# A change to a kernel

A Trainium2 kernel in raw Bass. Each change is traced through the code before it is run; then its result is given, and at the end why.

## The inputs

From the reference program:

~~~python
D_MODEL = 1024
BATCH = 1
SEQ = 256
DEPTH = 1
DEC_BATCH = 8
DEC_SEQ = 8
PAST_LEN = 1024
PAGE_SIZE = 128
HEAD_DIM = 64
N_FOX_HEADS = 8
N_MOBA_HEADS = 8
FOX_WIDTH = N_FOX_HEADS * HEAD_DIM
MOBA_WIDTH = N_MOBA_HEADS * HEAD_DIM
IN_WIDTH = 3 * FOX_WIDTH + N_FOX_HEADS + 3 * MOBA_WIDTH
FOX_QBLOCK = 128
MOBA_BLOCK = 256
MOBA_TOPK = 3
MOBA_QCHUNK = 16
T5_BUCKETS = 32
T5_MAX_DIST = 128
N_GROUPS = 4
EXPERTS_PER_GROUP = 8
N_EXPERTS = N_GROUPS * EXPERTS_PER_GROUP
TOPK_IN_GROUP = 2
D_EXPERT = D_MODEL // 4
MOE_ROW_BLOCK = 128
RMS_EPS = 1e-6
kernel_name = 'hymba_fox_moba_hmoe_decode_step'
~~~

The reference program's inputs, by name, type and shape:

~~~text
x_prompt: float32 [1, 256, 1024]
x_sample: float32 [8, 8, 1024]
cache_fox_k: float32 [1, 80, 128, 8, 64]
cache_fox_v: float32 [1, 80, 128, 8, 64]
cache_fox_logf: float32 [1, 80, 128, 8]
cache_moba_k: float32 [1, 80, 128, 8, 64]
cache_moba_v: float32 [1, 80, 128, 8, 64]
page_table: int32 [8, 8]
c_prompt: float32 [1, 1024]
c_sample: float32 [8, 1024]
w_ada: float32 [1, 1024, 6144]
b_ada: float32 [1, 6144]
g_attn: float32 [1, 1024]
w_in: float32 [1, 1024, 3080]
b_forget: float32 [1, 8]
g_out_fox: float32 [1, 512]
g_out_moba: float32 [1, 512]
t5_bias: float32 [32, 8]
w_out: float32 [1, 1024, 1024]
g_ffn: float32 [1, 1024]
w_router_group: float32 [1, 1024, 4]
b_router_group: float32 [1, 4]
w_router_expert: float32 [1, 1024, 32]
b_router_expert: float32 [1, 32]
w1: float32 [1, 32, 1024, 256]
w3: float32 [1, 32, 1024, 256]
w2: float32 [1, 32, 256, 1024]
g_final: float32 [1024]
~~~

## The kernel

This version passes the check below. Parts that the changes do not touch are left out, as marked.

~~~python
from contextlib import ExitStack
import numpy as np
import concourse.bass as bass
from concourse import mybir
F32 = mybir.dt.float32
I32 = mybir.dt.int32
U32 = mybir.dt.uint32
ALU = mybir.AluOpType
ACT = mybir.ActivationFunctionType
AX = mybir.AxisListType
P = 128
D = 1024
KC = D // P
NP = 256
NB = 8
NQ = 8
NS = NB * NQ
NT = NP + NS
TILES = [(0, P), (P, P), (2 * P, NS)]
# ... lines 20 to 29 left out
NE = NG * EPG
DE = 256
FC = DE // P
BLK = 64
ASSIGN = 2 * NT
SORTED = ASSIGN + BLK
MAXOV = (ASSIGN - 1) // BLK
BUCKETS = 32
# ... lines 38 to 49 left out
NLATE = P
# ... lines 51 to 54 left out
def make_constants():
    c = np.zeros((P, NCONST + NEARLY + NLATE), np.float32)
    k, m = np.arange(P)[:, None], np.arange(P)[None, :]
    def put(name, v):
        a, b = CONST[name]
        c[:, a:b] = v
    put("ident", k == m)
    put("ones", 1.0)
    put("suf_lo", (k // 32 == m // 32) & (k > m))
    put("suf_page", k // 32 > m // 32)
    head, group, query = 2 * (m // 32) + m // 8 % 2, m // 16 % 2, m % 8
    put("pick", np.where(k < 64, (group == 0) & (k % 8 == head), (group == 1) & (k % 64 == 8 * head + query)))
    put("pick_own", (k < 64) & (k % 8 == query))
    seq = np.arange(NB)[None, :]
    put("of_seq", (k >= 64) | (k // 8 == seq))
    put("of_seq_own", (k < 64) & (k // 8 == seq))
    put("moba_neg", np.where(k // 16 % 2 == 1, NEG, 0.0))
    put("causal", np.where(np.arange(2 * P)[None, :] <= P + k, 0.0, NEG))
    j, q = np.arange(P)[:, None], np.arange(NS)[None, :]
    put("own_mask", np.where((j // NQ == q // NQ) & (q <= j), 0.0, NEG))
    put("neg_prefix", np.where((j // NQ == q // NQ) & (j <= q), -1.0, 0.0))
    put("before", k < m)
    put("block_no", np.array([[1, 2, 3, 4]]))
    put("iota32", np.arange(NE)[None, :])
    put("iota_ov", np.arange(MAXOV)[None, :])
    put("lane", k % 32)
    put("row_no", k % BLK)
# ... lines 82 to 88 stand in the diff
    half = BUCKETS // 2
    large = half + (np.log(np.maximum(dist, 1).astype(np.float32) / half) / np.float32(np.log(P / half))
                    * half).astype(np.int32)
    bucket = np.where(dist < half, dist, np.minimum(large, BUCKETS - 1))
# ... lines 93 to 96 left out
def trunk_kernel(nc, ins, outs):
# ... lines 98 to 105 left out
    scr_h = nc.dram_tensor("scr_h", (NT, D), F32).ap()
    scr_g = nc.dram_tensor("scr_g", (NSEQ, D), F32).ap()
    scr_y = nc.dram_tensor("scr_y", (ASSIGN + MAXOV * BLK, D), F32).ap()
    y_halves = scr_y[0:ASSIGN, :].rearrange("r (h n) -> (r h) n", h=2)
    with ExitStack() as ctx:
# ... lines 111 to 114 left out
        RS = 3
        SLOT = 8 * D
# ... lines 117 to 119 left out
        slot = [ring[:, i * SLOT:(i + 1) * SLOT] for i in range(RS)]
        eplace = [3, 2, 1, 0]
        eslot = [ring[:, i * ESLOT:(i + 1) * ESLOT] for i in eplace]
        work = sb("work", [P, 19456])
# ... lines 124 to 138 left out
        def const(name, rows=P):
            a, b = CONST[name]
            return cst[0:rows, a:b] if a < NCONST else early[0:rows, a - NCONST:b - NCONST]
# ... lines 142 to 157 left out
        def region(a, n):
            return work[:, a:a + n]
# ... lines 160 to 197 left out
        y_st = region(14848, D).rearrange("p (a n) -> p a n", a=2)
# ... lines 199 to 202 left out
        y_a = region(0, 3 * D).rearrange("p (t d) -> p t d", t=3)
        y_b3 = [region(3072, D), region(4096, D), region(17408, D)]
        small = sb("small", [P, 640])
# ... lines 206 to 214 left out
        rt = sb("rt", [P, 254])
# ... lines 216 to 228 left out
        wt = rt[:, 174:180].rearrange("p (a t) -> p a t", a=2)
        ids = rt[:, 180:186].rearrange("p (a t) -> p a t", a=2)
        poss = rt[:, 192:198].rearrange("p (a t) -> p a t", a=2)
        ss_f = rt[:, 198:201]
        ei8 = sb("ei8", [P, 3, 8], U32)
        posu = sb("posu", [P, 6], U32)
        y_row = sb("y_row", [P, NE], U32)
        row_tok = sb("row_tok", [P, ASSIGN // P], U32)
        NJ = ASSIGN // P
# ... lines 238 to 241 left out
        back_no = region(17264, NLATE)
        whole = region(17248, 6)
        frac = region(17254, 6)
        sel_e = small[:, 108:204].rearrange("p (t n) -> p t n", t=3)
        A = region(16064, 192).rearrange("p (a t n) -> p a t n", a=2, t=3)
        Asum = small[:, 204:300].rearrange("p (t n) -> p t n", t=3)
        rank = small[:, 300:396].rearrange("p (t n) -> p t n", t=3)
        tmp6 = region(15872, 192).rearrange("p (i n) -> p i n", i=6)
        tmp3 = small[:, 396:492].rearrange("p (t n) -> p t n", t=3)
        place_m = small[:, 492:588].rearrange("p (t n) -> p t n", t=3)
        cnt = p_half[:, 0:32]
        start = p_half[:, 32:64]
        extra = p_half[:, 64:96]
        ovb = p_half[:, 96:128]
        rowf = p_half[:, 128:160]
        ov_off = p_half[:, 160:192]
# ... lines 258 to 265 stand in the diff
        mr_s = [rstd[:, NP:], region(18176, NS)]
        e_sig = region(17408, DE).rearrange("p (a n) -> p a n", a=2)
# ... lines 268 to 273 stand in the diff
        assert MAXOV == 9
        ps = [ctx.enter_context(nc.psum_tensor(f"ps{i}", [P, 512], F32)) for i in range(8)]
        ring_in = [sem(f"ring_in{i}") for i in range(RS)]
        k_in = [sem(f"k_in{g}") for g in range(2)]
# ... lines 278 to 281 left out
        out_mm = sem("out_mm")
        table_in, cst_in, c_in, par_in, x_in, small_in = [sem(n) for n in (
            "table_in", "cst_in", "c_in", "par_in", "x_in", "small_in")]
        head_in = sem("head_in")
        y_in = [sem(f"y_in{t}") for t in range(3)]
        names = """fin_x fin_scaled v_row pool_set page_in c_exp ada_half ada_row mod_tp head_tp head_ev x_tp
# ... lines 288 to 293 left out
            lg_ready sel_rdy rank_mm tabs slot idx_mm idx h_out htok_tp htok_ev g2_tp g2_ev sort_tp
            sorted_a sorted_v h_mm h_exp hid hid_tp hid_t y_ev_a y_ev_v y_dma0 y_dma1 ov_in ov_hx ov_h ov_exp
            ov_hid zero_dma fin_sq fin_sqrt fin_v fin_out r_a""".split()
        S = {n: sem(n) for n in names}
# ... lines 298 to 302 left out
        FIRST = HELD + 1
# ... lines 304 to 310 left out
        PROJ = ([(True, 2, j * P, j) for j in range(8)]
# ... lines 312 to 314 left out
        def proj_evac(r):
            transposed, _, _, d = PROJ[r]
# ... lines 317 to 339 left out
        OUT_ROUNDS = ([(m, 0, NP) for m in range(4)] + [(m, 0, NT) for m in range(4, KC)]
# ... lines 341 to 344 left out
        def _(sp):
            sp.dma_start(c_row[0:1, :], c_prompt).then_inc(c_in, 16)
            sp.dma_start(c_row[1:NSEQ, :], c_sample).then_inc(c_in, 16)
# ... lines 348 to 399 left out
            sp.wait_ge(S["sort_tp"], 2 * (ASSIGN // P))
# ... lines 401 to 407 left out
            def load_w2_dyn(e, k, inc):
                if W2_PARTS[k] == 1:
                    sp.dma_start(w2_of[k], expert_at(w2, e, "o (k p) n -> p (o k) n")).then_inc(inc, 16)
                else:
                    for f in range(FC):
                        sp.dma_start(w2_rows[k][f], w2[0, bass.ds(e, 1), f * P:(f + 1) * P, :]
# ... lines 414 to 417 left out
            with sp.Fori(0, (NE - HELD - 2) // HELD) as turn:
                for k in range(HELD):
# ... lines 420 to 423 left out
                    sp.wait_ge(out_mm, turn * HELD + k + 1)
                    load_w2_dyn(e - 2, k, w2_in[k])
            for e in (NE - 2, NE - 1):
                sp.wait_ge(out_mm, e - HELD + 1)
                load_w2(e, place(e)[0])
            sp.wait_ge(out_mm, 26 + 1)
            sp.wait_ge(c_in, 48)
            sp.dma_start(g_prompt, scr_g[0:1, :].partition_broadcast(P).rearrange("p o n -> p (o n)")
                         ).then_inc(par_in, 16)
            sp.dma_start(g_sample[0:NS, :], bass.AP(scr_g.tensor, D, [[D, NB], [0, NQ], [1, D]])
# ... lines 434 to 440 stand in the diff
                    e = sp.value_load(ov_i[0:1, bass.ds(i + MAXOV, 1)], min_val=0, max_val=NE - 1)
# ... lines 442 to 447 stand in the diff
        @block.gpsimd
        def _(pool):
            nc.gpsimd.memset(page_no[:], 0).then_inc(S["pool_set"], 1)
            zeros = work[0:BLK, 9216:9216 + D]
            nc.gpsimd.memset(zeros, 0.0).then_inc(S["pool_set"], 1)
# ... lines 453 to 459 left out
            pool.wait_ge(S["pool_set"], 1)
# ... lines 461 to 467 left out
            pool.indirect_dma_start(logf_pages, None, cache_fox_logf[0].rearrange("r t h -> r (t h)"),
                                    bass.IndirectOffsetOnAxis(page_no[:, 0:1], 0)).then_inc(S["logf_in"], 16)
# ... lines 470 to 478 left out
            pool.wait_ge(S["pool_set"], 2)
            pool.dma_start(scr_y[ASSIGN:, :].rearrange("(j p) d -> p j d", p=BLK),
                           zeros.unsqueeze(1).broadcast_to([BLK, MAXOV, D])).then_inc(S["zero_dma"], 16)
# ... lines 482 to 508 left out
            def load_values(p):
# ... lines 510 to 513 left out
                for g in range(2):
                    load_rows(cache_v[g], slot[1 + p % 2][:, 4096 * g:4096 * g + 4096], p, v_in[p % 2])
# ... lines 516 to 526 left out
            pool.dma_start(back_no, consts[:, NCONST + NEARLY:]).then_inc(small_in, 16)
            for t, (t0, n) in enumerate(TILES):
                pool.wait_ge(S["htok_ev"], 6 + 2 * t)
                pool.dma_start(scr_h[t0:t0 + n, :], h_tok[0:n, t, :]).then_inc(S["h_out"], 16)
            pool.wait_ge(S["idx"], 1)
            pool.wait_ge(S["h_out"], 16 * 3)
            for j in range(NJ):
                pool.indirect_dma_start(h_rows[:, j, :], None, scr_h, bass.IndirectOffsetOnAxis(row_tok[:, j:j + 1], 0)
                                        ).then_inc(rows_in[j][0], 16)
            pool.wait_ge(S["sorted_a"], ASSIGN // P)
            pool.wait_ge(S["sorted_v"], ASSIGN // P)
            pool.wait_ge(S["tabs"], 1)
            def block_columns(e, par, first=False):
                r = pool.value_load(start_i[0:1, bass.ds(e, 1)], min_val=0, max_val=ASSIGN)
                if not first:
                    pool.wait_ge(S["h_mm"], e - 1)
                nc.gpsimd.tensor_copy(h_cur[:, par], h_sort[:, :, bass.ds(r, BLK)]).then_inc(S["hx"], 1)
# ... lines 544 to 572 stand in the diff
            act.dma_start(x_tok[0:NS, 2, :], x_sample.rearrange("b i d -> (b i) d")).then_inc(x_in, 16)
            at = 0
            for v, n in ((b_ada, 48), (g_attn, 8), (g_ffn, 8), (g_out_fox, 4), (g_out_moba, 4)):
                act.dma_start(par_row[at:at + n, :], v[0].rearrange("(a p) -> a p", p=P)).then_inc(par_in, 16)
# ... lines 577 to 579 left out
            for k in range(0, KC, 2):
                act.wait_ge(S["x_tp"], k + 1)
                nc.scalar.copy(xT[:, k, :], ps[k % 4][:, 0:NT]).then_inc(S["x_ev_a"], 1)
# ... lines 583 to 587 left out
            def ada_evac(m):
# ... lines 589 to 591 left out
                nc.scalar.copy(ada_row[m % 2], ps[6 + m % 2][:, 0:256]).then_inc(S["ada_row"], 1)
# ... lines 593 to 597 left out
            def proj_round(r):
                act.wait_ge(S["proj_mm"], r + 1)
                if r == SAMPLE_VALUES[0]:
                    (d0, s0), (d1, s1) = sample_values(r)
                    nc.scalar.copy(d0, s0)
                    nc.scalar.copy(d1, s1).then_inc(S["proj_a"], 1)
# ... lines 604 to 664 left out
            def prompt_turned(n):
# ... lines 666 to 668 left out
                nc.scalar.copy(pr_pt[:, n % 2, :], ps[4 + n % 2][:, 0:384]).then_inc(S["pr_pt"], 1)
# ... lines 670 to 675 left out
            for p in range(9):
# ... lines 677 to 682 left out
                if p == 5:
                    set_queries(1)
                    nc.scalar.copy(k_own[:, 0:PC, :], qkT[:, PC:2 * PC, NP:])
                    nc.scalar.copy(k_own[:, PC:, :], qkT[:, 3 * PC:4 * PC, NP:]).then_inc(S["q_set"], 1)
            def pick(p):
                nc.scalar.activation(pick_b[p % 2], const("pick"), ACT.Copy, scale=const("of_seq")[:, p:p + 1])
                nc.scalar.activation(pick_own_b[p % 2], const("pick_own", NS), ACT.Copy,
                                     scale=const("of_seq_own", NS)[:, p:p + 1]).then_inc(S["pick_set"], 1)
            def turned_keys(p, j0, j1):
                for j in range(j0, j1, 2):
                    act.wait_ge(S["kt_tp"], 16 * p + j + 1)
                    dst, src = key_evac(p, j)
                    nc.scalar.copy(dst, src).then_inc(S["kt_a"], 1)
# ... lines 696 to 705 left out
            def pair_turned(p):
# ... lines 707 to 711 left out
                nc.scalar.copy(p_own, ps[4][0:NS, 0:P]).then_inc(S["p_ev"], 1)
# ... lines 713 to 748 left out
            for r, (k, t0, t1) in enumerate(OUT_ROUNDS):
                act.wait_ge(S["wo_done"], r + 1)
                nc.scalar.activation(sq[:, k, t0:t1], xT[:, k, t0:t1], ACT.Square).then_inc(S["sq2"], 1)
# ... lines 752 to 761 left out
            for r in range(12):
                act.wait_ge(S["htok_tp"], r + 1)
                dst, src = tok_evac(r)
                nc.scalar.copy(dst, src).then_inc(S["htok_ev"], 1)
# ... lines 766 to 770 left out
            for hf in range(2):
                nc.scalar.copy(g2_row[:, 512 * hf:512 * hf + 512], ps[hf][0:NSEQ, :]).then_inc(S["g2_ev"], 1)
            act.wait_ge(S["g2_ev"], 2)
            act.dma_start(scr_g, g2_row).then_inc(c_in, 16)
# ... lines 775 to 778 left out
            def block_exp(e, par, hidden_full, done):
                act.wait_ge(hidden_full, e + 1)
                nc.scalar.activation(e_sig[:, par, :], ps[par][:, 0:P], ACT.Exp, scale=-1.0).then_inc(done, 1)
            def block_turned(e, par):
                act.wait_ge(S["hid_tp"], e + 1)
                nc.scalar.copy(hid_t[:, par, :, :], ps[6][:, 0:P].rearrange("p (f t) -> p f t", f=FC)
                               ).then_inc(S["hid_t"], 1)
            def block_y_act(par, before, done):
                act.wait_ge(out_mm, done)
                if before is not None:
                    act.wait_ge(S[f"y_dma{par}"], before * 16)
                nc.scalar.copy(y_st[0:BLK, par, :], ps[2 + par][0:BLK, :]).then_inc(S["y_ev_a"], 1)
            def store_overflow(i):
                act.wait_ge(S["y_ev_a"], i + NE + 1)
                act.wait_ge(S["y_ev_v"], i + NE + 1)
                for hf in range(2):
                    act.dma_start(scr_y[bass.ds(i * BLK + ASSIGN, BLK), 512 * hf:512 * hf + 512],
                                  y_st[BLK * hf:BLK * hf + BLK, 0, :]).then_inc(S["y_dma0"], 16)
            block_exp(0, 0, S["h_mm"], S["h_exp"])
            def act_step(e):
                block_exp(e, e % 2, S["h_mm"], S["h_exp"])
                block_turned(e - 1, (e - 1) % 2)
                if e >= 2:
                    block_y_act(e % 2, e // 2 - 1 if e >= 4 else None, e - 1)
            for e in range(1, FIRST):
                act_step(e)
            with act.Fori(0, TURNS) as turn:
                for k in range(HELD):
                    e = turn * HELD + FIRST + k
                    par = (FIRST + k) % 2
                    block_exp(e, par, S["h_mm"], S["h_exp"])
                    block_turned(e - 1, 1 - par)
                    block_y_act(par, turn * (HELD // 2) + (FIRST + k) // 2 - 1, e - 1)
            for e in range(LAST, NE):
# ... lines 813 to 819 stand in the diff
                    block_exp(i, 0, S["ov_h"], S["ov_exp"])
                    block_turned(i + NE, 0)
                    act.wait_ge(S["y_dma0"], i * 32 + 16 * (NE // 2))
                    act.wait_ge(out_mm, i + NE + 1)
                    nc.scalar.copy(y_st[0:BLK, 0, :], ps[2][0:BLK, :]).then_inc(S["y_ev_a"], 1)
                    store_overflow(i)
            def final_scale(t):
                n = TILES[t][1]
                act.wait_ge(y_in[t], 32)
                nc.scalar.activation(y_a[0:n, t, :], y_a[0:n, t, :], ACT.Copy, scale=wt[0:n, 0, t:t + 1]
                                     ).then_inc(S["fin_scaled"], 1)
            def final_root(t):
                n = TILES[t][1]
                ss = ss_f[0:n, t:t + 1]
                act.wait_ge(S["fin_x"], t + 1)
                nc.scalar.activation(y_b3[t][0:n, :], x_tok2[0:n, t, :], ACT.Square, accum_out=ss
# ... lines 836 to 841 stand in the diff
                    final_root(t - 1)
            final_root(2)
            act.wait_ge(S["fin_v"], 2)
# ... lines 845 to 852 left out
        def _(v):
            chain = [0]
            def link(ins):
                chain[0] += 1
                ins.then_inc(S["vl"], 1)
                v.wait_ge(S["vl"], chain[0])
            tt, ts, stt = nc.vector.tensor_tensor, nc.vector.tensor_scalar, nc.vector.scalar_tensor_tensor
# ... lines 860 to 862 left out
            link(ts(c_sig, c_sig, 1.0, None, ALU.add))
# ... lines 864 to 866 left out
            bias_rows = work[0:H, 17408:17408 + WROW]
            nc.vector.memset(bias_rows, NEG).then_inc(S["t5_ev"], 1)
            for k in range(1, KC, 2):
                v.wait_ge(S["x_tp"], k + 1)
                nc.vector.tensor_copy(xT[:, k, :], ps[k % 4][:, 0:NT]).then_inc(S["x_ev_v"], 1)
# ... lines 872 to 874 left out
            def inv_rms(dst, src, n):
                ts(dst, src, 1.0 / n, EPS, ALU.mult, ALU.add).then_inc(S["var_done"], 1)
# ... lines 877 to 905 left out
            for k in range(KC):
                a, b = [modT[:, m * KC + k, 0:1] for m in (MOD_SCALE1, MOD_SHIFT1)]
                ts(hT[:, k, 0:NP], hT[:, k, 0:NP], a, b, ALU.mult, ALU.add).then_inc(S["h_done"], 1)
            v.wait_ge(cst_in, 16)
            v.wait_ge(table_in, 16)
            for a in range(4):
                rows = slice(32 * a, 32 * a + 32)
                ts(v_row[rows, :], tables[rows, :].rearrange("p (g a) -> p g a", a=4)[:, :, a], float(PAGE // 4),
                   const("lane")[rows, :], ALU.mult, ALU.add).then_inc(S["v_row"], 1)
            def proj_round(r):
# ... lines 916 to 922 left out
                ts(dst, src, scale, None, ALU.mult).then_inc(S["proj_v"], 1)
# ... lines 924 to 931 left out
            nc.vector.tensor_copy(lfT[:, NT // 2:], ps[4][32:32 + H, 0:NT // 2]).then_inc(S["fg_v"], 1)
            v.wait_ge(S["fg_v"], 1)
            link(ts(lfT[:], lfT[:], bfg[:, 0:1], None, ALU.add))
            stt(az, lfT[:], -1.0, lfT[:], ALU.mult, ALU.max).then_inc(S["fg_v"], 1)
# ... lines 936 to 940 left out
            ts(ez, ez, 1.0, None, ALU.add).then_inc(S["fg_v"], 1)
# ... lines 942 to 1018 left out
            def prompt_max(n):
# ... lines 1020 to 1030 left out
                ts(pr_m[:, n % 4, :], pr_m[:, n % 4, :], -1.0, None, ALU.mult).then_inc(S["pr_max"], 1)
            def prompt_norm(n):
# ... lines 1033 to 1035 left out
                ts(pr_p[n % 4][1], pr_p[n % 4][1], pr_l[:, n % 4, 1:2], None, ALU.mult).then_inc(S["pr_norm"], 1)
# ... lines 1037 to 1060 left out
            def pair_bias(p):
# ... lines 1062 to 1078 left out
                ts(bias5, pen5, top1, None, ALU.subtract).then_inc(S["bias_set"], 1)
# ... lines 1080 to 1085 left out
            def pair_scaled(p):
# ... lines 1087 to 1089 left out
                ts(o_nat, ps[3][:, 0:2 * P], inv1, None, ALU.mult).then_inc(S["o_set"], 1)
# ... lines 1091 to 1100 left out
            for p in range(NB):
# ... lines 1102 to 1116 left out
                if p < 2:
                    v.wait_ge(S["ossq"], p + 1)
                    ts(mr_p[p], ps[5][:, 0:NP], 1.0 / W, EPS, ALU.mult, ALU.add).then_inc(S["var_done"], 1)
                pair_scaled(p)
            pair_output(NB - 1)
            for g in range(2):
                v.wait_ge(S["ossq_s"], g + 1)
                ts(mr_s[g], ps[g][:, 0:NS], 1.0 / W, EPS, ALU.mult, ALU.add).then_inc(S["var_done"], 1)
# ... lines 1125 to 1133 left out
            def out_round(r):
                m, t0, t1 = OUT_ROUNDS[r]
# ... lines 1136 to 1155 left out
            ts(rstd[:, 0:NP], ps[0][:, 0:NP], 1.0 / D, EPS, ALU.mult, ALU.add).then_inc(S["var_done"], 1)
# ... lines 1157 to 1164 left out
            ts(rstd[:, NP:], ps[1][:, 0:NS], 1.0 / D, EPS, ALU.mult, ALU.add).then_inc(S["var_done"], 1)
# ... lines 1166 to 1188 left out
            tt(tex.unsqueeze(2), em8[:, :, 1:2], em8[:, :, 0:1], ALU.subtract).then_inc(S["lg_ready"], 1)
            link(nc.vector.tensor_copy(ids, ei8[:, :, 0:2].rearrange("p t a -> p a t")))
            link(tt(A.rearrange("p a t n -> p (a t) n"), const("iota32").unsqueeze(1).broadcast_to([P, 6, NE]),
                    ids.rearrange("p a t -> p (a t)").unsqueeze(2).broadcast_to([P, 6, NE]), ALU.is_equal))
            link(nc.vector.memset(A[NS:, :, 2, :], 0.0))
            tt(Asum, A[:, 0], A[:, 1], ALU.add).then_inc(S["sel_rdy"], 1)
# ... lines 1195 to 1197 left out
            link(tt(start, start, ps[2][:, 96:128], ALU.subtract))
            link(tt(place_m, rank_ps, start.unsqueeze(1).broadcast_to([P, 3, NE]), ALU.add))
            link(stt(tmp6.rearrange("p (a t) n -> p a t n", a=2), A, 1.0 / P,
                     place_m.unsqueeze(1).broadcast_to([P, 2, 3, NE]), ALU.mult, ALU.mult))
            link(nc.vector.tensor_reduce(frac, tmp6, AX.X, ALU.add))
            link(tt(past, frac.unsqueeze(2).broadcast_to([P, 6, NJ + 1]),
                    const("iota32")[:, 0:NJ + 1].unsqueeze(1).broadcast_to([P, 6, NJ + 1]), ALU.is_ge))
            link(nc.vector.tensor_reduce(whole, past, AX.X, ALU.add))
            link(tt(in_tile, past[:, :, 0:NJ], past[:, :, 1:NJ + 1], ALU.subtract))
            link(tt(frac, frac, whole, ALU.subtract))
            v.wait_ge(small_in, 16 * 7)
            tt(tok_in.rearrange("p (a t) j -> p a t j", a=2), in_tile.rearrange("p (a t) j -> p a t j", a=2),
               const("tok_no").unsqueeze(1).unsqueeze(3).broadcast_to([P, 2, 3, NJ]), ALU.mult)
            tt(at_col, back_no.unsqueeze(1).broadcast_to([P, 6, P]),
               frac.unsqueeze(2).broadcast_to([P, 6, P]), ALU.is_equal).then_inc(S["slot"], 1)
            link(nc.vector.tensor_copy(rank, rank_ps))
            link(nc.vector.tensor_copy(cnt, ps[2][:, 96:128]))
            v.wait_ge(S["idx_mm"], 1)
            nc.vector.tensor_copy(row_tok[:], ps[3][:, 0:NJ]).then_inc(S["idx"], 1)
            link(ts(extra, cnt, float(BLK), None, ALU.is_gt))
            for m in range(2, NT // BLK):
                link(stt(extra, cnt, float(BLK * m), extra, ALU.is_gt, ALU.add))
            link(nc.vector.tensor_tensor_scan(ovb, ones32, extra, 0.0, ALU.mult, ALU.add))
# ... lines 1221 to 1231 stand in the diff
            link(tt(tmp3, tmp3, ov_off.unsqueeze(1).broadcast_to([P, 3, NE]), ALU.mult))
            link(tt(place_m, tmp3, rank, ALU.add))
            link(tt(place_m, place_m, start.unsqueeze(1).broadcast_to([P, 3, NE]), ALU.add))
# ... lines 1235 to 1241 stand in the diff
            link(tt(wt[:, 1, :], wt[:, 1, :], gsum, ALU.mult))
            link(nc.vector.reciprocal(wt[:, 0, :], wt[:, 1, :]))
            link(tt(wt[:, 1, :], wt[:, 0, :], tex, ALU.mult))
            for j in range(NJ):
                v.wait_ge(S["sort_tp"], 2 * j + 2)
# ... lines 1247 to 1266 stand in the diff
                steps = [lambda: ts(s, s, 1.0, None, ALU.add), lambda: nc.vector.reciprocal(s, s),
                         lambda: tt(s, s, a, ALU.mult), lambda: tt(hid[:, par, :], s, b, ALU.mult)]
                for i, st in enumerate(steps):
                    if i:
                        v.wait_ge(hid_sig, e * 4 + i)
                    st().then_inc(hid_sig, 1)
            def block_y(par, before, done):
                v.wait_ge(out_mm, done)
                if before is not None:
                    v.wait_ge(S[f"y_dma{par}"], before * 16)
                nc.vector.tensor_copy(y_st[BLK:, par, :], ps[2 + par][BLK:, :]).then_inc(S["y_ev_v"], 1)
            def dve_step(e):
                hidden(e, e % 2, S["h_exp"], S["hid"])
                if e >= 2:
# ... lines 1281 to 1286 stand in the diff
                    hidden(e, (FIRST + k) % 2, S["h_exp"], S["hid"])
                    block_y((FIRST + k) % 2, turn * (HELD // 2) + (FIRST + k) // 2 - 1, e - 1)
# ... lines 1289 to 1295 stand in the diff
                    v.wait_ge(S["ov_h"], i + 1)
                    hidden(i, 0, S["ov_exp"], S["ov_hid"])
                    v.wait_ge(out_mm, i + NE + 1)
                    v.wait_ge(S["y_dma0"], i * 32 + 16 * (NE // 2))
                    nc.vector.tensor_copy(y_st[BLK:, 0, :], ps[2][BLK:, :]).then_inc(S["y_ev_v"], 1)
            v.wait_ge(par_in, 16 * 8)
            def final_sum(t):
                n = TILES[t][1]
                a, b, x = y_a[0:n, t, :], y_b3[t][0:n, :], x_tok2[0:n, t, :]
                v.wait_ge(S["fin_scaled"], t + 1)
                link(stt(a, b, wt[0:n, 1, t:t + 1], a, ALU.mult, ALU.add))
                link(tt(a, a, g_of[t][0:n, :], ALU.mult))
                tt(x, x, a, ALU.add).then_inc(S["fin_x"], 1)
            def final_norm(t):
                n = TILES[t][1]
# ... lines 1311 to 1314 left out
                stt(x, x, ss_f[0:n, t:t + 1], gfin[0:n, :], ALU.mult, ALU.mult).then_inc(S["fin_v"], 1)
# ... lines 1316 to 1321 left out
        def _(pe):
            mm, tp = nc.tensor.matmul, nc.tensor.transpose
            pe.wait_ge(cst_in, 16)
            pe.wait_ge(c_in, 32)
# ... lines 1326 to 1374 left out
            tp(ps[5][:, 0:72], par_row, const("ident", 72)[:, 0:72]).then_inc(S["head_tp"], 1)
# ... lines 1376 to 1382 left out
            def forget_gate():
# ... lines 1384 to 1389 left out
                mm(ps[7][0:H, 0:REV + FWD], t5[:], dist_oh, start=True, stop=True).then_inc(S["t5_mm"], 1)
            def key_rows(r):
                g, t = r // 3, r % 3
                t0, n = TILES[t]
# ... lines 1394 to 1440 left out
            def proj_round(r):
# ... lines 1442 to 1448 left out
                for k in range(KC):
# ... lines 1450 to 1459 left out
                    else:
                        t0, n = TILES[d[1]]
# ... lines 1462 to 1618 left out
            mm(ps[2][:, 64:68], pick_b[0], tab_sum, start=True, stop=True).then_inc(S["cb_mm"], 1)
# ... lines 1620 to 1638 left out
            def out_round(r):
                m, t0, t1 = OUT_ROUNDS[r]
# ... lines 1641 to 1669 left out
            def tok_turn(r):
                which, t, hf = TOK_ROUNDS[r]
                src = (xT, hT)[which]
                t0, n = TILES[t]
                if r >= 4:
                    pe.wait_ge(S["htok_ev"], r - 3)
                for c in range(4):
                    last = tp(ps[4 + r % 4][0:n, c * P:(c + 1) * P], src[:, 4 * hf + c, t0:t0 + n], ident)
# ... lines 1678 to 1681 left out
            for k in range(KC):
                pe.wait_ge(S["h2_prompt"], k + 1)
                for t, (t0, n) in enumerate(TILES[0:2]):
                    mm(ps[1 + t][0:n, 0:36], hT[:, k, t0:t0 + n], wr[:, k, :], start=(k == 0), stop=(k == KC - 1))
            pe.wait_ge(S["h2_normed"], KC + 1)
            for k in range(KC):
                last = mm(ps[3][0:NS, 0:36], hT[:, k, NP:], wr[:, k, :], start=(k == 0), stop=(k == KC - 1))
# ... lines 1689 to 1692 left out
            mm(ps[2][:, 0:96], const("before"), Asum, start=True, stop=False)
            mm(ps[2][:, 32:96], ones, Asum[:, 0:2, :], start=False, stop=False)
            mm(ps[2][:, 64:96], ones, Asum[:, 0, :], start=False, stop=True)
            for t in range(3):
                last = mm(ps[2][:, 96:128], ones, Asum[:, t, :], start=(t == 0), stop=(t == 2))
# ... lines 1698 to 1700 left out
                last = tp(ps[k // 4][0:NSEQ, k % 4 * P:(k % 4 + 1) * P], gate2[:, k, :], ident)
            last.then_inc(S["g2_tp"], 1)
            pe.wait_ge(S["g2_ev"], 2)
            pe.wait_ge(S["slot"], 1)
# ... lines 1705 to 1710 stand in the diff
                    pe.wait_ge(S["sorted_a"], j - 1)
                    pe.wait_ge(S["sorted_v"], j - 1)
                for hf in range(2):
                    for k in range(4):
# ... lines 1715 to 1717 left out
            def block_hidden(k, par, done):
                w = w13_of[k]
                for c in range(KC):
                    for f in range(FC):
                        o = ps[par][BLK * f:BLK * f + BLK, 0:DE].rearrange("t (a n) -> t a n", a=2)
                        last = mm(o, h_cur[:, par, c, :], w[:, c, f], start=(c == 0), stop=(c == KC - 1))
                last.then_inc(done, 1)
            def block_turn(par):
                tp(ps[6][:, 0:P], hid[:, par, :], ident).then_inc(S["hid_tp"], 1)
            def block_out(k, par, freed):
                for f in range(FC):
                    for hf in range(2):
                        last = mm(ps[2 + par][BLK * hf:BLK * hf + BLK, :], hid_t[:, par, f, :],
                                  w2_rows[k][f][:, 512 * hf:512 * hf + 512], start=(f == 0), stop=(f == FC - 1))
                last.then_inc(freed, 1)
            def step_hidden(e, par, k, used):
# ... lines 1734 to 1737 left out
                block_hidden(k, par, S["h_mm"])
            def step_out(e, par, k, used):
                pe.wait_ge(S["hid_t"], e + 1)
                pe.wait_ge(w2_in[k], used * 16 * W2_PARTS[k])
                if not (isinstance(e, int) and e < 2):
                    pe.wait_ge(S["y_ev_a"], e - 1)
                    pe.wait_ge(S["y_ev_v"], e - 1)
                block_out(k, par, out_mm)
            def step_turn(e, par):
                pe.wait_ge(S["hid"], e * 4 + 4)
                if not (isinstance(e, int) and e < 1):
                    pe.wait_ge(S["hid_t"], e)
                block_turn(par)
            def pe_step(e):
                step_hidden(e, e % 2, *place(e))
                step_turn(e - 1, (e - 1) % 2)
# ... lines 1754 to 1758 left out
            with pe.Fori(0, TURNS) as turn:
                for k in range(HELD):
                    e = turn * HELD + FIRST + k
                    par = (FIRST + k) % 2
                    step_hidden(e, par, *place_in_turn(turn, k))
                    step_turn(e - 1, 1 - par)
# ... lines 1765 to 1772 stand in the diff
            nov = pe.value_load(nov_i[0:1, 0:1], min_val=0, max_val=MAXOV)
            with pe.If(nov > 0):
                with pe.Fori(0, nov) as i:
                    pe.wait_ge(S["ov_in"], i * 48 + 48)
# ... lines 1777 to 1781 left out
                    pe.wait_ge(S["y_ev_a"], i + NE)
                    pe.wait_ge(S["y_ev_v"], i + NE)
                    block_out(0, 0, out_mm)
# ... lines 1785 to 1792 left out
def kernel(**inputs):
# ... lines 1794 to 1800 left out
    outs = [nc.dram_tensor(f"out_{i}", s, F32, kind="ExternalOutput").ap() for i, s in enumerate(_OUTS)]
# ... lines 1802 to 1804 left out
~~~

## The check

Each version is built for the chip and then run in the instruction-level simulator with its race detector on. The run must end, and the outputs must be finite and agree with the reference within bounds. A version can fail by a data race, a semaphore race, a deadlock, NaN or inf, wrong values, a read of memory that it has not written, or a refusal by the build. The simulator fills memory that was never written with NaN and refuses most reads of bytes that still belong to an earlier tile.

## Change 1, to the kernel above

~~~diff
--- before.py
+++ after.py
@@ -82,7 +82,7 @@
     tok = P * np.arange(3)[None, :] + k
     put("tok_no", np.where(tok < NT, tok, 0))
     put("back_no", (m - P) / P)
-    put("row_half", 2 * (k % BLK) + k // BLK)
+    put("row_half", k // BLK)
     return c
 def make_distance_onehot():
     dist = np.concatenate([REV - 1 - np.arange(REV), np.arange(FWD)])
@@ -258,8 +258,12 @@
         ones32 = p_half[:, 192:224]
         ov_hi = rt[0:1, 202:234]
         ov_tab = rt[0:1, 234:252].rearrange("p (a n) -> p a n", a=2)
-        ov_a = work[0:1, 14848:14848 + MAXOV * NE].rearrange("p (j n) -> p j n", j=MAXOV)
-        ov_b = work[0:1, 14848 + MAXOV * NE:14848 + 2 * MAXOV * NE].rearrange("p (j n) -> p j n", j=MAXOV)
+        ov_a = small[0:1, 0:MAXOV * NE].rearrange("p (j n) -> p j n", j=MAXOV)
+        ov_b = small[0:1, MAXOV * NE:2 * MAXOV * NE].rearrange("p (j n) -> p j n", j=MAXOV)
+        ranks = rt[:, 42:48]
+        at_rank = region(16384, 6 * BLK).rearrange("p (i m) -> p i m", i=6)
+        row_val = region(16768, 192).rearrange("p (a t n) -> p a t n", a=2, t=3)
+        y_last = region(15872, 512)
         sq_early = [region(17408, NP), region(17408 + NP, NP), small[:, 0:NP], small[:, NP:2 * NP]]
         root_load = small[:, 639:640]
         mr_p = [rstd[:, 0:NP], region(17920, NP)]
@@ -268,6 +272,7 @@
         hid = region(17408 + DE, DE).rearrange("p (a n) -> p a n", a=2)
         hid_t = region(17920, 2 * FC * BLK).rearrange("p (a f t) -> p a f t", a=2, f=FC)
         eps_col = rt[:, 253:254]
+        ov_mark = rt[:, 252:253]
         start_i = sb("start_i", [1, NE], I32)
         ov_i = sb("ov_i", [1, 2 * MAXOV], I32)
         nov_i = sb("nov_i", [1, 1], I32)
@@ -434,7 +439,7 @@
                          ).then_inc(par_in, 16)
             sp.dma_start(gfin, g_final.rearrange("(o d) -> o d", o=1).partition_broadcast(P)
                          .rearrange("p o n -> p (o n)")).then_inc(par_in, 16)
-            sp.wait_ge(S["tabs"], 2)
+            sp.wait_ge(S["tabs"], 3)
             nov = sp.value_load(nov_i[0:1, 0:1], min_val=0, max_val=MAXOV)
             with sp.If(nov > 0):
                 with sp.Fori(0, nov) as i:
@@ -442,6 +447,12 @@
                     sp.wait_ge(out_mm, i + NE)
                     load_w13_dyn(e, 0, S["ov_in"])
                     load_w2_dyn(e, 0, S["ov_in"])
+            sp.wait_ge(S["pool_set"], 3)
+            for par in range(2):
+                sp.wait_ge(S[f"y_dma{par}"], 16 * NE // 2)
+            for t, (t0, n) in enumerate(TILES):
+                sp.dma_start(y_a[0:n, t, :], scr_y[t0:t0 + n, :]).then_inc(y_in[t], 16)
+                sp.dma_start(y_b3[t][0:n, :], scr_y[NT + t0:NT + t0 + n, :]).then_inc(y_in[t], 16)
             sp.wait_ge(S["out_fox"], 16 * 8)
             sp.wait_ge(S["out_moba"], 16 * 6)
             sp.wait_ge(S["fin_out"], 16 * 3)
@@ -544,29 +555,39 @@
             def store_block(e):
                 pool.wait_ge(S["y_ev_a"], e + 1)
                 pool.wait_ge(S["y_ev_v"], e + 1)
-                pool.indirect_dma_start(y_halves, bass.IndirectOffsetOnAxis(y_row[:, e:e + 1], 0), y_st[:, e % 2, :],
+                pool.indirect_dma_start(y_halves, bass.IndirectOffsetOnAxis(y_row[:, e:e + 1], 0),
+                                        y_last if e == NE - 1 else y_st[:, e % 2, :],
                                         None, bounds_check=2 * ASSIGN - 1, oob_is_err=False
                                         ).then_inc(S[f"y_dma{e % 2}"], 16)
             for e in range(NE):
                 block_columns(e, e % 2, e < 2)
+                if e == 4:
+                    pool.wait_ge(S["tabs"], 2)
                 if e >= 4:
                     store_block(e - 4)
             for e in range(NE - 4, NE):
                 store_block(e)
-            for par in range(2):
-                pool.wait_ge(S[f"y_dma{par}"], 16 * NE // 2)
-            pool.wait_ge(S["tabs"], 2)
+            pool.wait_ge(S["tabs"], 3)
             nov = pool.value_load(nov_i[0:1, 0:1], min_val=0, max_val=MAXOV)
             with pool.If(nov > 0):
+                for par in range(2):
+                    pool.wait_ge(S[f"y_dma{par}"], 16 * NE // 2)
                 with pool.Fori(0, nov) as i:
                     r = pool.value_load(ov_i[0:1, bass.ds(i, 1)], min_val=0, max_val=ASSIGN)
                     nc.gpsimd.tensor_copy(h_cur[:, 0], h_sort[:, :, bass.ds(r, BLK)]).then_inc(S["ov_hx"], 1)
                     pool.wait_ge(S["y_dma0"], i * 32 + 16 * (NE // 2) + 32)
-            for t, (_, n) in enumerate(TILES):
-                for a, y in enumerate((y_a[0:n, t, :], y_b3[t][0:n, :])):
-                    pool.indirect_dma_start(y, None, scr_y,
-                                            bass.IndirectOffsetOnAxis(posu[0:n, 3 * a + t:3 * a + t + 1], 0)
-                                            ).then_inc(y_in[t], 16)
+                nc.gpsimd.memset(ov_mark, 0.0).then_inc(S["pool_set"], 1)
+                for t, (_, n) in enumerate(TILES):
+                    pool.wait_ge(y_in[t], 32)
+                    for a, y in enumerate((y_a[0:n, t, :], y_b3[t][0:n, :])):
+                        pool.indirect_dma_start(y, None, scr_y,
+                                                bass.IndirectOffsetOnAxis(posu[0:n, 3 * a + t:3 * a + t + 1], 0),
+                                                bounds_check=ASSIGN + MAXOV * BLK - 1, oob_is_err=False
+                                                ).then_inc(y_in[t], 16)
+                for t in range(3):
+                    pool.wait_ge(y_in[t], 64)
+            nc.gpsimd.memset(ov_mark, 0.0).then_inc(S["pool_set"], 1)
+            nc.gpsimd.memset(ov_mark, 0.0).then_inc(S["slot"], 1)
         @block.scalar
         def _(act):
             act.dma_start(x_tok[:, 0:2, :], x_prompt[0].rearrange("(t p) d -> p t d", p=P)).then_inc(x_in, 16)
@@ -813,7 +834,8 @@
                 act_step(e)
             block_turned(NE - 1, 1)
             block_y_act(0, NE // 2 - 1, NE - 1)
-            block_y_act(1, NE // 2 - 1, NE)
+            act.wait_ge(out_mm, NE)
+            nc.scalar.copy(y_last[0:BLK, :], ps[3][0:BLK, :]).then_inc(S["y_ev_a"], 1)
             nov = act.value_load(nov_i[0:1, 0:1], min_val=0, max_val=MAXOV)
             with act.If(nov > 0):
                 with act.Fori(0, nov) as i:
@@ -836,6 +858,7 @@
                                      ).then_inc(S["fin_sq"], 1)
                 act.wait_ge(S["fin_sq"], t + 1)
                 nc.scalar.activation(ss, ss, ACT.Sqrt, scale=1.0 / D, bias=eps_col[0:n, :]).then_inc(S["fin_sqrt"], 1)
+            act.wait_ge(S["slot"], 3)
             for t in range(3):
                 final_scale(t)
                 if t:
@@ -1221,11 +1244,16 @@
             link(nc.vector.tensor_copy(ov_hi, ovb[0:1, :]))
             link(tt(ovb, ovb, extra, ALU.subtract))
             link(nc.vector.tensor_copy(start_i[:], start[0:1, :]))
-            link(ts(rowf, cnt, const("row_no"), float(2 * ASSIGN), ALU.is_le, ALU.mult))
-            link(stt(rowf, start, 2.0, rowf, ALU.mult, ALU.add))
-            link(ts(rowf, rowf, const("row_half"), None, ALU.add))
-            link(nc.vector.tensor_copy(y_row[:], rowf))
             nc.vector.memset(h_sort[:, :, ASSIGN:], 0.0).then_inc(S["tabs"], 1)
+            link(tt(tmp6.rearrange("p (a t) n -> p a t n", a=2), A, rank.unsqueeze(1).broadcast_to([P, 2, 3, NE]),
+                    ALU.mult))
+            link(nc.vector.tensor_reduce(ranks, tmp6, AX.X, ALU.add))
+            link(ts(ranks, ranks, 1.0 / P, -1.0, ALU.mult, ALU.add))
+            for a in range(2):
+                stt(row_val[:, a], const("tok_no").unsqueeze(2).broadcast_to([P, 3, NE]), float(a * NT), A[:, a],
+                    ALU.add, ALU.mult)
+            tt(at_rank, back_no[:, 0:BLK].unsqueeze(1).broadcast_to([P, 6, BLK]),
+               ranks.unsqueeze(2).broadcast_to([P, 6, BLK]), ALU.is_equal).then_inc(S["slot"], 1)
             link(ts(ov_off, ovb, float(BLK), float(ASSIGN - BLK), ALU.mult, ALU.add))
             link(tt(ov_off, ov_off, start, ALU.subtract))
             link(ts(tmp3, rank, float(BLK), None, ALU.is_ge))
@@ -1235,7 +1263,8 @@
             for a in range(2):
                 link(tt(tmp3, A[:, a], place_m, ALU.mult))
                 link(nc.vector.tensor_reduce(poss[:, a, :], tmp3, AX.X, ALU.add))
-            link(nc.vector.tensor_copy(posu[:].rearrange("p (a t) -> p a t", a=2), poss))
+            link(ts(ranks, poss.rearrange("p a t -> p (a t)"), float(ASSIGN), 4096.0, ALU.is_lt, ALU.mult))
+            link(tt(posu[:], poss.rearrange("p a t -> p (a t)"), ranks, ALU.add))
             v.wait_ge(S["r_a"], 2)
             link(nc.vector.reduce_sum(gsum, gex, AX.X))
             link(ts(wt[:, 1, :], tex, 1.0, None, ALU.add))
@@ -1247,20 +1276,26 @@
                 nc.vector.tensor_copy(h_sort[:, 4:8, j * P:(j + 1) * P],
                                       ps[2 * (j % 2) + 1][:, :].rearrange("p (k n) -> p k n", k=4)
                                       ).then_inc(S["sorted_v"], 1)
-            v.wait_ge(c_in, 48)
+            v.wait_ge(S["idx_mm"], 2)
+            link(ts(rowf, cnt, const("row_no"), float(2 * ASSIGN), ALU.is_le, ALU.mult))
+            link(stt(rowf, ps[3][:, 32:64], 2.0, rowf, ALU.mult, ALU.add))
+            ts(y_row[:], rowf, const("row_half"), None, ALU.add).then_inc(S["tabs"], 1)
             jb = const("iota_ov", 1).unsqueeze(2).broadcast_to([1, MAXOV, NE])
-            link(tt(ov_a, ovb[0:1, :].unsqueeze(1).broadcast_to([1, MAXOV, NE]), jb, ALU.is_le))
-            link(tt(ov_b, ov_hi.unsqueeze(1).broadcast_to([1, MAXOV, NE]), jb, ALU.is_gt))
-            link(tt(ov_a, ov_a, ov_b, ALU.mult))
-            link(tt(ov_b, ov_a, const("iota32", 1).unsqueeze(1).broadcast_to([1, MAXOV, NE]), ALU.mult))
-            link(nc.vector.tensor_reduce(ov_tab[:, 1, :], ov_b, AX.X, ALU.add))
-            link(tt(ov_b, jb, ovb[0:1, :].unsqueeze(1).broadcast_to([1, MAXOV, NE]), ALU.subtract))
-            link(ts(ov_b, ov_b, float(BLK), float(BLK), ALU.mult, ALU.add))
-            link(tt(ov_b, ov_b, start[0:1, :].unsqueeze(1).broadcast_to([1, MAXOV, NE]), ALU.add))
-            link(tt(ov_b, ov_b, ov_a, ALU.mult))
-            link(nc.vector.tensor_reduce(ov_tab[:, 0, :], ov_b, AX.X, ALU.add))
-            link(nc.vector.tensor_copy(ov_i[:], ov_tab.rearrange("p a n -> p (a n)")))
-            nc.vector.tensor_copy(nov_i[:], ov_hi[:, NE - 1:NE]).then_inc(S["tabs"], 1)
+            def overflow_tables(part):
+                if part == 0:
+                    link(tt(ov_a, ovb[0:1, :].unsqueeze(1).broadcast_to([1, MAXOV, NE]), jb, ALU.is_le))
+                    link(tt(ov_b, ov_hi.unsqueeze(1).broadcast_to([1, MAXOV, NE]), jb, ALU.is_gt))
+                    link(tt(ov_a, ov_a, ov_b, ALU.mult))
+                    link(tt(ov_b, ov_a, const("iota32", 1).unsqueeze(1).broadcast_to([1, MAXOV, NE]), ALU.mult))
+                    link(nc.vector.tensor_reduce(ov_tab[:, 1, :], ov_b, AX.X, ALU.add))
+                else:
+                    link(tt(ov_b, jb, ovb[0:1, :].unsqueeze(1).broadcast_to([1, MAXOV, NE]), ALU.subtract))
+                    link(ts(ov_b, ov_b, float(BLK), float(BLK), ALU.mult, ALU.add))
+                    link(tt(ov_b, ov_b, start[0:1, :].unsqueeze(1).broadcast_to([1, MAXOV, NE]), ALU.add))
+                    link(tt(ov_b, ov_b, ov_a, ALU.mult))
+                    link(nc.vector.tensor_reduce(ov_tab[:, 0, :], ov_b, AX.X, ALU.add))
+                    link(nc.vector.tensor_copy(ov_i[:], ov_tab.rearrange("p a n -> p (a n)")))
+                    nc.vector.tensor_copy(nov_i[:], ov_hi[:, NE - 1:NE]).then_inc(S["tabs"], 1)
             def hidden(e, par, exp_sig, hid_sig):
                 v.wait_ge(exp_sig, e + 1)
                 a, b, s = ps[par][:, 0:P], ps[par][:, P:2 * P], e_sig[:, par, :]
@@ -1281,6 +1316,8 @@
                     block_y(e % 2, e // 2 - 1 if e >= 4 else None, e - 1)
             for e in range(FIRST):
                 dve_step(e)
+                if e < 2:
+                    overflow_tables(e)
             with v.Fori(0, TURNS) as turn:
                 for k in range(HELD):
                     e = turn * HELD + FIRST + k
@@ -1289,7 +1326,8 @@
             for e in range(LAST, NE):
                 dve_step(e)
             block_y(0, NE // 2 - 1, NE - 1)
-            block_y(1, NE // 2 - 1, NE)
+            v.wait_ge(out_mm, NE)
+            nc.vector.tensor_copy(y_last[BLK:, :], ps[3][BLK:, :]).then_inc(S["y_ev_v"], 1)
             nov = v.value_load(nov_i[0:1, 0:1], min_val=0, max_val=MAXOV)
             with v.If(nov > 0):
                 with v.Fori(0, nov) as i:
@@ -1705,6 +1743,12 @@
             for i in range(6):
                 last = mm(ps[3][:, 0:NJ], at_col[:, i, :], tok_in[:, i, :], start=(i == 0), stop=(i == 5))
             last.then_inc(S["idx_mm"], 1)
+            pe.wait_ge(S["slot"], 2)
+            for half in range(2):
+                for i in range(6):
+                    last = mm(ps[3][BLK * half:BLK * half + BLK, 32:64], at_rank[:, i, :],
+                              row_val[:, i // 3, i % 3, :], start=(i == 0), stop=(i == 5))
+            last.then_inc(S["idx_mm"], 1)
             for j in range(ASSIGN // P):
                 pe.wait_ge(rows_in[j][0], rows_in[j][1] + 16)
                 if j >= 2:
@@ -1765,8 +1809,8 @@
                     step_out(e - 2, par, *place_in_turn(turn, k, 2))
             for e in range(LAST, NE):
                 pe_step(e)
+            step_turn(NE - 1, 1)
             step_out(NE - 2, 0, *place(NE - 2))
-            step_turn(NE - 1, 1)
             step_out(NE - 1, 1, *place(NE - 1))
             pe.wait_ge(S["y_ev_a"], NE)
             pe.wait_ge(S["y_ev_v"], NE)
~~~

### Trace

1. Hunks in order.
 - Constant `row_half` becomes `k // BLK`.
 - `ov_a`, `ov_b` move to `small[0:1, 0:576]`. New names: `ranks` (`rt` 42:48), `at_rank` (work 16384..16768), `row_val` (16768..16960), `y_last` (15872..16384), `ov_mark` (`rt` 252).
 - SP: `tabs` target 3, then plain loads of `scr_y` rows into `y_a`, `y_b3` after `pool_set` 3 and `y_dma` 256 each.
 - Pool: block 31 stores from `y_last`; `tabs` 2 at e == 4; the gather by `posu` sits inside `If(nov > 0)`; increments of `pool_set` and `slot` at the end.
 - ACT: last copy goes to `y_last`; wait on `slot` 3 before the final stage.
 - DVE: early `y_row` removed; `ranks`, `row_val`, `at_rank` added with `slot` 2; `posu` gets +4096 for non-overflow places; `y_row` computed after the sort loop from `ps[3][:, 32:64]`; overflow tables split over e = 0, 1; the wait on `c_in` 48 removed.
 - PE: a second matmul group into `ps[3][:, 32:64]`, `idx_mm` 2; `step_turn(NE - 1, 1)` moved one line up.

2. Arithmetic of the new index. ASSIGN = 640, MAXOV = 9, NJ = 5. `ranks` = rank/128 - 1 and `back_no[:, 0:64]` = (m - 128)/128, both exact in fp32, so `at_rank` is 1 only where rank = m < 64. Rows of tile 2 past NS have A = 0: their rank of 0 matches m = 0, but `row_val` multiplies by `A[:, a]`, so they add 0. `row_val` = tok + a·320 at the chosen expert. With i = 3a + t on both operands, `ps[3][64·half + m, 32 + n]` is the assignment row of place m in expert n. Doubling it and adding the half matches `y_halves`, so the intended formula is right.

3. Operands of that group. The outputs start at partitions 0 and 64, with `start=(i == 0)` once per half. The PSUM page says the flag clears bits over the bank in the written quadrants only. Half 0 takes quadrants 0 and 1, half 1 takes 2 and 3, so neither disturbs the other. Columns 0:5 were copied to `row_tok` before DVE raised `slot` to 2. `at_rank` may overlap `at_col` (its place is left out), but DVE passed `idx_mm` 1, the end of PE's reads of `at_col`, before writing it.

4. How long does `ps[3][:, 32:64]` live? PE issues the group, increments `idx_mm` to 2, then enters `for j in range(ASSIGN // P)`. The destination of the transposes is in a left-out line, but their consumer is printed: DVE waits `sort_tp >= 2 * j + 2` and copies `ps[2 * (j % 2) + 1][:, :].rearrange("p (k n) -> p k n", k=4)`. For j = 0 that is bank 1. For j = 1 it is bank 3, all 512 columns; for j = 3 bank 3 again. So the transposes of j = 1 fill the whole of `ps[3]`, columns 32:64 included. Before j = 1 PE waits only on `rows_in[1]`; the waits on `sorted_a`, `sorted_v` begin at j = 2.

5. Where does DVE read the group's result? `v.wait_ge(S["idx_mm"], 2)` and `stt(rowf, ps[3][:, 32:64], 2.0, rowf, ...)` come after the DVE loop over j. By then DVE has waited for `sort_tp` 10, so both overwrites of bank 3 are complete. The `idx_mm` wait is long satisfied and guards nothing. The read is ordered after the writes of j = 1 and j = 3, so it is no race; it simply gets transposed activations of j = 3, columns 32..63, in place of assignment rows.

6. Could a later PE write to bank 3 collide with that read? The next one is `block_out` of e = 1 (`ps[2 + par]`), which needs `hid_t` of block 1, hence DVE's `hidden(1)`, issued after the read. It does not collide.

7. Follow the value. `rowf` = 2·h + (0 or 1280), plus 0 or 1, is written to U32 `y_row`. The h values are normalised activations of order one, so used lanes mostly hold rows of the first few, or a negative that is converted out of range or to 0. Unused lanes may land just below 1280, or are dropped by `bounds_check=1279, oob_is_err=False`. The 32 scatters thus name only a handful of the 1280 half rows of `scr_y[0:640]`.

8. The readers: SP loads `scr_y[t0:t0 + n, :]` and `scr_y[NT + t0:NT + t0 + n, :]` for all three tiles, that is rows 0..639. The pool's zero DMA fills `scr_y[ASSIGN:, :]` only, rows from 640 up. Nothing else printed writes rows 0..639, so most are never written and hold NaN. `final_scale` multiplies `y_a` by `wt`, `final_sum` adds `y_b3`, and the result is added to `x_tok2`. With nov > 0 the gather replaces only overflow tokens' rows; the +4096 puts others above 1215, where they are skipped.

9. Semaphores of the tail. With nov = 0: `pool_set` 2 to 3 and `slot` 2 to 3 come from the pool; SP then loads, ACT waits `slot` 3 and `y_in[t]` 32. With nov > 0, going by the counts alone: the memset inside the branch gives 3, SP loads, pool waits 32, gathers, waits 64, then raises `slot`. PE's waits on `slot` 1 and 2 precede the out matmuls that `store_block` depends on, so the pool's increment cannot stand in for DVE's. `tabs` runs 1, 2, 3, all on DVE in order; pool waits 2 only at e == 4, before its first store. No cycle appears.

10. Space reuse. `ov_a`, `ov_b` cover `Asum`, `rank`, `tmp3` and `place_m`, whose printed readers are finished before e = 0. `y_last` covers `tmp6` and `A`, last read before the sort loop. The slot before `step_out(NE - 2)` for `step_turn(NE - 1, 1)` needs `hid` 128 and `hid_t` 31; ACT turns block 30 in `act_step(31)`, independent of out 30, so it closes.

11. The removed wait on `c_in` 48. It ordered the `scr_g` store, which reads `g2_row`, before DVE's writes at 14848. `y_st` still lies there and is written from block 0's output on. Whether `g2_row` shares that space, or ACT waits in lines 775-778, is left out; a race there is possible but not shown.

12. Weighing. The loss of `ps[3][:, 32:64]` is certain on every schedule: ordered, silent, and turned into scattered garbage row numbers. Unwritten rows of `scr_y`, which hold NaN, are then read by SP's loads. The open `g2_row` question ranks below it, and merely wrong finite values are unlikely with so many rows unwritten. The forecast is NaN in the output.

Verdict before the run: it produces NaN or inf (chance of passing: 4 in 100).

### Result

The version failed with a data race.

~~~text
RaceCondition: Single-core race (core 0)
WRITE(work) without proper synchronization with prior op READ(work) that updates c_in to 48, but this WRITE only waited on c_in >= 32. The prior op is SDMA packets on HWDGE queue of Activation (qActDynamicHW) engines 0,1,2,3,4,5,6,7,8 (#23 on engine 0).
Prior Instruction I-1836 : ACT DMACopy wait:S[g2_ev]>=2 out=[dt.float32@scr_g_set:[[1024, 9], [1, 1024]]] in=[dt.float32@work_set+14848:[[19456, 9], [1, 1024]]] queue=qActDynamicHW mode=Copy oob_is_err=True cce_op=AluOpType.bypass single_packet=False ant_dge_precooked=True  update:S[c_in]+=16
Current Instruction I-1858 : ACT TensorCopy wait:S[out_mm]>=1 out=[dt.float32@work_set+14848:[[19456, 64], [1, 512]]] in=[dt.float32@ps2_set:[[512, 64], [1, 512]]]  update:S[y_ev_a]++1
~~~

## Why change 1 failed

Another version passed the same check. Against the failing version:

~~~diff
--- before.py
+++ after.py
@@ -272,7 +272,7 @@
         hid = region(17408 + DE, DE).rearrange("p (a n) -> p a n", a=2)
         hid_t = region(17920, 2 * FC * BLK).rearrange("p (a f t) -> p a f t", a=2, f=FC)
         eps_col = rt[:, 253:254]
-        ov_mark = rt[:, 252:253]
+        ov_mark, ov_mark2 = rt[:, 252:253], rt[:, 48:49]
         start_i = sb("start_i", [1, NE], I32)
         ov_i = sb("ov_i", [1, 2 * MAXOV], I32)
         nov_i = sb("nov_i", [1, 1], I32)
@@ -576,7 +576,7 @@
                     r = pool.value_load(ov_i[0:1, bass.ds(i, 1)], min_val=0, max_val=ASSIGN)
                     nc.gpsimd.tensor_copy(h_cur[:, 0], h_sort[:, :, bass.ds(r, BLK)]).then_inc(S["ov_hx"], 1)
                     pool.wait_ge(S["y_dma0"], i * 32 + 16 * (NE // 2) + 32)
-                nc.gpsimd.memset(ov_mark, 0.0).then_inc(S["pool_set"], 1)
+                nc.gpsimd.memset(rt[:, 49:50], 0.0).then_inc(S["pool_set"], 1)
                 for t, (_, n) in enumerate(TILES):
                     pool.wait_ge(y_in[t], 32)
                     for a, y in enumerate((y_a[0:n, t, :], y_b3[t][0:n, :])):
@@ -587,7 +587,7 @@
                 for t in range(3):
                     pool.wait_ge(y_in[t], 64)
             nc.gpsimd.memset(ov_mark, 0.0).then_inc(S["pool_set"], 1)
-            nc.gpsimd.memset(ov_mark, 0.0).then_inc(S["slot"], 1)
+            nc.gpsimd.memset(ov_mark2, 0.0).then_inc(S["slot"], 1)
         @block.scalar
         def _(act):
             act.dma_start(x_tok[:, 0:2, :], x_prompt[0].rearrange("(t p) d -> p t d", p=P)).then_inc(x_in, 16)
@@ -1276,9 +1276,10 @@
                 nc.vector.tensor_copy(h_sort[:, 4:8, j * P:(j + 1) * P],
                                       ps[2 * (j % 2) + 1][:, :].rearrange("p (k n) -> p k n", k=4)
                                       ).then_inc(S["sorted_v"], 1)
+            v.wait_ge(c_in, 48)
             v.wait_ge(S["idx_mm"], 2)
             link(ts(rowf, cnt, const("row_no"), float(2 * ASSIGN), ALU.is_le, ALU.mult))
-            link(stt(rowf, ps[3][:, 32:64], 2.0, rowf, ALU.mult, ALU.add))
+            link(stt(rowf, ps[7][:, 0:32], 2.0, rowf, ALU.mult, ALU.add))
             ts(y_row[:], rowf, const("row_half"), None, ALU.add).then_inc(S["tabs"], 1)
             jb = const("iota_ov", 1).unsqueeze(2).broadcast_to([1, MAXOV, NE])
             def overflow_tables(part):
@@ -1746,7 +1747,7 @@
             pe.wait_ge(S["slot"], 2)
             for half in range(2):
                 for i in range(6):
-                    last = mm(ps[3][BLK * half:BLK * half + BLK, 32:64], at_rank[:, i, :],
+                    last = mm(ps[7][BLK * half:BLK * half + BLK, 0:32], at_rank[:, i, :],
                               row_val[:, i // 3, i % 3, :], start=(i == 0), stop=(i == 5))
             last.then_inc(S["idx_mm"], 1)
             for j in range(ASSIGN // P):
~~~

ACT stores `g2_row` with `act.dma_start(scr_g, g2_row).then_inc(c_in, 16)`, which takes `c_in` from 32 to 48. The message gives its source as `work_set+14848`, 9 rows of 1024. `y_st` starts at the same column, and block 0's `nc.scalar.copy(y_st[0:BLK, par, :], ...)` (I-1858) writes 512 columns there on 64 partitions, so partitions 0 to 8 overlap.

I-1858 waits only on `out_mm` 1. Change 1 moved `ov_a`, `ov_b` out of 14848 and dropped `v.wait_ge(c_in, 48)`. In the passing kernel that DVE wait stood before `hidden(0)`, whose `hid` led through PE's turn, ACT's `hid_t` and `block_out` to `out_mm` 1. It therefore guarded `y_st` too.

The repair puts `v.wait_ge(c_in, 48)` back ahead of `hidden`; this is a real order and cures the race.

The deciding rule comes from the message and the DMA page of the Trainium skill: only the full completion count shows that a DMA has finished, and issuing the copy later on the same ACT queue does not. A chip could thus store expert output in `scr_g`; the many steps between make that improbable, not impossible (not run).

The trace in hindsight. Step 11 reached the removed wait and the right buffers, then dropped it as "possible but not shown", and step 12 ranked it below NaN. The printed code allowed more. The only increments of `c_in` printed are the two loads of `c` and the `scr_g` store, and DVE's wait for 48 stood just before its writes to 14848. That placing points to `g2_row` lying there. The chain from `hidden(0)` to `out_mm` 1 was printed as well, and step 11 did not walk it.

Step 12 also misjudged order: the detector stops at block 0's copy, long before SP's loads of the unwritten `scr_y` rows.

Steps 4 and 5 stand on the code: the j = 1 and j = 3 transposes fill bank 3 before DVE reads `ps[3][:, 32:64]`. That is likely a second fault (not run; the race came first). The passing version reads `ps[7][:, 0:32]` there, so it lacks it. The NaN consequence of steps 7 and 8 is likewise not run.

To carry over. When a change moves a buffer and deletes the wait in front of its writes, list every other tile on the old bytes and follow the signal chain from that wait to their first writes on other engines.
